# A change to a kernel

A Trainium2 kernel in raw Bass. Each change is traced through the code before it is run; then its result is given, and at the end why.

## The inputs

From the reference program:

~~~python
D_MODEL = 1024
BATCH = 1
SEQ = 512
DEPTH = 1
D_A = D_MODEL
CONV_A_WIDTH = 3
D_R = (D_MODEL * 5) // 4
N_RG_BLOCKS = 10
RG_BLOCK = D_R // N_RG_BLOCKS
CONV_R_WIDTH = 4
RG_C = 8.0
SPLITS = (D_A, 2 * D_A, 3 * D_A, 3 * D_A + D_R, 3 * D_A + 2 * D_R, 3 * D_A + 2 * D_R + D_MODEL)
D_IN = 3 * D_A + 2 * D_R + 2 * D_MODEL
N_EXPERTS = 16
N_GROUPS = 4
EXPERTS_PER_GROUP = N_EXPERTS // N_GROUPS
TOP_K = 2
D_FF_EXPERT = D_MODEL // 2
DN_ALPHA = (2.0 * DEPTH) ** 0.25
DN_BETA = (8.0 * DEPTH) ** -0.25
LN_EPS = 1e-5
kernel_name = 'hybrid_conv_rglru_grouped_moe_deepnorm'
_drawn_inputs = setup_inputs
def setup_inputs(seed: int = 0) -> dict:
    key = jax.random.key(seed)
    ks = jax.random.split(key, 24)
    def nrm(k, shape, scale):
        return jax.random.normal(k, shape, jnp.float32) * scale
    u = jax.random.uniform(ks[10], (DEPTH, D_R), jnp.float32, minval=0.9, maxval=0.999)
    p = u ** (1.0 / RG_C)
    rg_lambda = jnp.log(p) - jnp.log1p(-p)
    return {
        'x': nrm(ks[0], (BATCH, SEQ, D_MODEL), 1.0),
        'w_in': nrm(ks[1], (DEPTH, D_MODEL, D_IN), D_MODEL ** -0.5),
        'conv_a_w': nrm(ks[2], (DEPTH, CONV_A_WIDTH, D_A), CONV_A_WIDTH ** -0.5),
        'w_branch_a': nrm(ks[3], (DEPTH, D_A, D_MODEL), DN_BETA * D_A ** -0.5),
        'conv_r_w': nrm(ks[4], (DEPTH, CONV_R_WIDTH, D_R), CONV_R_WIDTH ** -0.5),
        'conv_r_b': nrm(ks[5], (DEPTH, D_R), 0.01),
        'w_rg_a': nrm(ks[6], (DEPTH, N_RG_BLOCKS, RG_BLOCK, RG_BLOCK), RG_BLOCK ** -0.5),
        'b_rg_a': nrm(ks[7], (DEPTH, N_RG_BLOCKS, RG_BLOCK), 0.01),
        'w_rg_x': nrm(ks[8], (DEPTH, N_RG_BLOCKS, RG_BLOCK, RG_BLOCK), RG_BLOCK ** -0.5),
        'b_rg_x': nrm(ks[9], (DEPTH, N_RG_BLOCKS, RG_BLOCK), 0.01),
        'rg_lambda': rg_lambda,
        'w_branch_r': nrm(ks[11], (DEPTH, D_R, D_MODEL), DN_BETA * D_R ** -0.5),
        'w_out': nrm(ks[12], (DEPTH, D_MODEL, D_MODEL), DN_BETA * D_MODEL ** -0.5),
        'ln1_g': 1.0 + nrm(ks[13], (DEPTH, D_MODEL), 0.02),
        'ln1_b': nrm(ks[14], (DEPTH, D_MODEL), 0.02),
        'w_router': nrm(ks[15], (D_MODEL, N_EXPERTS), D_MODEL ** -0.5),
        'b_router': nrm(ks[16], (N_EXPERTS,), 0.01),
        'w_exp_gate': nrm(ks[17], (DEPTH, N_EXPERTS, D_MODEL, D_FF_EXPERT), D_MODEL ** -0.5),
        'w_exp_up': nrm(ks[18], (DEPTH, N_EXPERTS, D_MODEL, D_FF_EXPERT), D_MODEL ** -0.5),
        'w_exp_down': nrm(ks[19], (DEPTH, N_EXPERTS, D_FF_EXPERT, D_MODEL), DN_BETA * D_FF_EXPERT ** -0.5),
        'ln2_g': 1.0 + nrm(ks[20], (DEPTH, D_MODEL), 0.02),
        'ln2_b': nrm(ks[21], (DEPTH, D_MODEL), 0.02),
    }
def setup_inputs(seed=0):
    import zlib
    import numpy as np
    out = dict(_drawn_inputs(seed))
    spreads = {}
    factors = {'b_rg_a': 84.043, 'b_rg_x': 32.393, 'ln2_g': 25.722, 'ln2_b': 23.947, 'conv_r_b': 2.717}
    for name, (base, spread) in spreads.items():
        noise = np.random.default_rng([zlib.crc32(name.encode()), seed]).standard_normal(out[name].shape)
        drawn = base * np.exp(spread * noise) if base else spread * noise
        out[name] = __import__('jax').numpy.asarray(drawn.astype(out[name].dtype))
    for name, factor in factors.items():
        out[name] = (out[name] * factor).astype(out[name].dtype)
    return out
~~~

## The kernel

This version passes the check below. Parts that the changes do not touch are left out, as marked.

~~~python
from contextlib import ExitStack
import concourse.bass as bass
from concourse import mybir
P = 128
F32 = mybir.dt.float32
F32R = mybir.dt.float32r
BF16 = mybir.dt.bfloat16
I32 = mybir.dt.int32
U32 = mybir.dt.uint32
ACT = mybir.ActivationFunctionType
ALU = mybir.AluOpType
AX = mybir.AxisListType.X
# ... lines 13 to 19 left out
        self.eng, self.sem, self.n = eng, sem, 0
    def link(self, ins):
        ins.then_inc(self.sem, 1)
        self.n = self.n + 1
        self.eng.wait_ge(self.sem, self.n)
# ... lines 25 to 30 left out
def trunk_moe(nc, x, w_in, conv_a_w, w_branch_a, conv_r_w, conv_r_b, w_rg_a, b_rg_a, w_rg_x, b_rg_x,
              rg_lambda, w_branch_r, w_out, ln1_g, ln1_b, w_router, b_router,
              w_exp_gate, w_exp_up, w_exp_down, ln2_g, ln2_b, out):
    _, S, D = x.shape
    DR = conv_r_b.shape[1]
    NE, DF = w_exp_gate.shape[1], w_exp_gate.shape[3]
    GRP = 4
    NG = NE // GRP
    KD, KR, KF = D // P, DR // P, DF // P
    TT = S // P
    ALPHA = 2.0 ** 0.25
    BLOCKS = NE + (2 * S - 1) // (P + 1)
    TRASH = S
# ... lines 44 to 64 left out
    x1d = nc.dram_tensor("x1d", (S + P, D), F32, kind="Internal").ap()
    acc = nc.dram_tensor("acc", (S + P, D), F32, kind="Internal").ap()
    tab = nc.dram_tensor("tab", (BLOCKS * P, 2), I32, kind="Internal").ap()
    with ExitStack() as ctx:
        base = (nc.sbuf_base + 31) // 32 * 32
        def at(name, kib, shape, dt=F32):
            return nc.alloc_sbuf_tensor_at(name, shape, dt, offset=base + int(kib * KIB))
        def sem(name):
            return ctx.enter_context(nc.semaphore(name))
# ... lines 74 to 102 left out
        x1 = at("x1", 186, [P, TT, D])
        ident = at("ident", 202, [P, P])
        before = at("before", 202.5, [P, P])
# ... lines 106 to 110 left out
        iota_e = at("iota_e", 204.9375, [P, NE])
        stat = at("stat", 206, [P, 48])
        dest = at("dest", 205.1875, [P, 2, TT], U32)
        ones_b = at("ones_b", 205.5, [P, P], BF16)
        before_b = at("before_b", 205.75, [P, P], BF16)
# ... lines 116 to 122 stand in the diff
        keys = at("keys", 205.34375, [P, 2, TT])
        tokid = at("tokid", 205.375, [P, TT, 2], BF16)
        r16 = [at(f"r16_{i}", 154 + 0.25 * i, [P, TT, NE]) for i in range(20)]
# ... lines 126 to 133 stand in the diff
        ln1_gb = at("ln1_gb", 96, [P, 2, D])
# ... lines 135 to 148 stand in the diff
        pairs = [ctx.enter_context(nc.psum_tensor(f"ps{n}", [P, 2, S], F32)) for n in "CDAB"]
        psC = pairs[0:2]
        psA, psB = ([pair[:, i, :] for i in range(2)] for pair in pairs[2:4])
        ps6 = [psC[0][:, 0, :], psC[0][:, 1, :], psC[1][:, 0, :], psC[1][:, 1, :], psB[0], psB[1]]
        back_ps = [pairs[2], pairs[2], pairs[0], pairs[1]]
# ... lines 154 to 157 left out
        masks = sem("masks")
        pool_step = sem("pool_step")
# ... lines 160 to 169 left out
        tile_done = sem("tile_done")
# ... lines 171 to 213 left out
        lmax_done = sem("lmax_done")
        exp_done = sem("exp_done")
        sel_done = sem("sel_done")
        pos_done = sem("pos_done")
        dest_done = sem("dest_done")
        plan_done = sem("plan_done")
        trash_zeroed = sem("trash_zeroed")
        tab_cleared = sem("tab_cleared")
        x1_stored = sem("x1_stored")
        acc_seeded = sem("acc_seeded")
# ... lines 224 to 226 left out
        pick_done = sem("pick_done")
# ... lines 228 to 231 left out
        e_landed = [sem(f"e_landed{s}") for s in range(6)]
        gu_hi = sem("gu_hi")
        gu_lo = sem("gu_lo")
        gu_used = sem("gu_used")
# ... lines 236 to 242 stand in the diff
        silu_done = sem("silu_done")
        h_done = sem("h_done")
        h_t = sem("h_t")
        h_h = sem("h_h")
        h_l = sem("h_l")
        y_evac = sem("y_evac")
        y_stored = sem("y_stored")
# ... lines 250 to 254 left out
        C_CR = lambda k, j: 3 * KD + k * KR + j
# ... lines 256 to 259 left out
        def load_expert(sp, b, s, expert=None, again=False):
# ... lines 261 to 276 left out
        def _(sp):
# ... lines 278 to 328 left out
            for n in range(HALVES * KD):
# ... lines 330 to 339 left out
                if n == 6:
                    for q, v in enumerate((ln1_g, ln1_b)):
                        sp.dma_start(ln1_gb[:, q, :], v.to_broadcast([P, D])).then_inc(ln1_landed, 16)
                if n in (7, 9, 11):
                    load_expert(sp, 0, (n - 1) // 2)
            for s in range(2):
                load_expert(sp, 1, s)
# ... lines 347 to 357 stand in the diff
            with sp.Fori(3, NE) as b:
                for s in range(4):
                    load_expert(sp, b, s, again=True)
# ... lines 361 to 365 left out
            more = sp.value_load(plan[0:1, 7:8], min_val=0, max_val=BLOCKS - NE)
            with sp.If(more > 0):
                with sp.Fori(0, more) as i:
# ... lines 369 to 371 left out
            for n, v in enumerate((ln2_g, ln2_b)):
                sp.dma_start(ln2_gb[:, n, :], v.to_broadcast([P, D])).then_inc(ln2_landed, 16)
            sp.wait_ge(y_stored, (more + NE) * 16)
            for t in range(TT):
                sp.dma_start(xa[:, t, :], acc[t * P:(t + 1) * P, :]).then_inc(got[t], 16)
# ... lines 377 to 381 left out
        def _(pool):
            nc.gpsimd.memset(ones[:], 1.0).then_inc(pool_step, 1)
            nc.gpsimd.memset(zero[:], 0.0).then_inc(pool_step, 1)
            nc.gpsimd.iota(iota_e[:], pattern=[[1, NE]], base=0, channel_multiplier=0,
                           allow_small_or_imprecise_dtypes=True).then_inc(pool_step, 1)
            nc.gpsimd.iota(slots[:], pattern=[[1, P]], base=0, channel_multiplier=0,
                           allow_small_or_imprecise_dtypes=True).then_inc(pool_step, 1)
            pool.wait_ge(pool_step, 4)
            nc.gpsimd.affine_select(out=ident[:], in_=ones[:], compare_op=ALU.is_equal, fill=0.0,
                                    base=0, pattern=[[-1, P]], channel_multiplier=1).then_inc(masks, 1)
            nc.gpsimd.affine_select(out=before[:], in_=ones[:], compare_op=ALU.is_gt, fill=0.0,
                                    base=0, pattern=[[1, P]], channel_multiplier=-1).then_inc(masks, 1)
            pool.wait_ge(masks, 2)
            nc.gpsimd.tensor_copy(before_b[:], before[:]).then_inc(masks, 1)
            nc.gpsimd.tensor_copy(ones_b[:], ones[:]).then_inc(masks, 1)
            for n in range(2):
                nc.gpsimd.iota(pick[:, n, :, 0], pattern=[[P, TT]], base=0,
                               channel_multiplier=1).then_inc(masks, 1)
            nc.gpsimd.iota(tokid[:, :, 0], pattern=[[0, TT]], base=0, channel_multiplier=1,
# ... lines 401 to 449 stand in the diff
                with pool.Fori(0, more) as i:
                    pool.wait_ge(y_stored, (i + NE) * 16)
                    pool.wait_ge(xe_t, i + NE)
# ... lines 453 to 460 stand in the diff
            for t in range(TT):
                pe.wait_ge(x_landed[t], 16)
                for k in range(KD):
                    mm = pe.transpose(pairs[t][:, k // 4, (k % 4) * P:(k % 4 + 1) * P],
                                      x1[:, t, k * P:(k + 1) * P], ident[:])
# ... lines 466 to 468 left out
            pe.transpose(psB[0][:, 0:NROW], rows[0:NROW, :], ident[0:NROW, 0:NROW]).then_inc(chan_t, 1)
# ... lines 470 to 478 left out
            def tile(N, p, bank, moving, K=KD, ready=None):
                pe.wait_ge(w_lo, N + 1)
                product(bank, (whi[p], wlo[p]), moving, K, ready).then_inc(tile_done, 1)
# ... lines 482 to 553 left out
            def warm(n, bank=psB[1]):
                for _ in range(n):
                    pe.matmul(bank, ehi[0][:, 0, 0:P], ehi[0][:, 0, :], start=True, stop=True)
# ... lines 557 to 580 left out
            warm(5)
            router(0)
            warm(3)
            x1_back(1)
            warm(5)
            router(1)
            warm(12)
            x1_back(2)
            warm(3)
            x1_back(3)
# ... lines 591 to 597 stand in the diff
                for q in range(t):
                    pe.matmul(psB[1][:, t * NE:(t + 1) * NE], ones_b[:], sel[:, q, :],
                              start=(q == 0), stop=False)
                pe.matmul(psB[1][:, t * NE:(t + 1) * NE], before_b[:], sel[:, t, :], start=(t == 0), stop=True)
            for q in range(TT):
# ... lines 603 to 615 stand in the diff
                for s in range(4):
                    if s % 2 == 0 and not first:
                        pe.wait_ge((silu_done, h_done)[s // 2], b)
# ... lines 619 to 633 left out
            def down(b, first=False):
                pe.wait_ge(h_l, b + 1)
                for s in range(2):
                    if not first:
                        pe.wait_ge(y_evac, b * 2 + (s - 1))
                    pe.wait_ge(d_lo, b * 2 + (s + 1))
                    for k in range(KF):
                        pe.matmul(psB[s], hT_hi[:, k, :], ehi[4 + s][:, k, :], start=(k == 0), stop=False)
                        pe.matmul(psB[s], hT_hi[:, k, :], elo[4 + s][:, k, :], start=False, stop=False)
                        mm = pe.matmul(psB[s], hT_lo[:, k, :], ehi[4 + s][:, k, :], start=False,
                                       stop=(k == KF - 1))
                    mm.then_inc(d_used, 1)
            warm(4, psB[0])
            for e in range(2):
                pe.wait_ge(by_done, e + 1)
                for t in range(TT):
# ... lines 650 to 670 stand in the diff
            down(NE - 1)
            pe.wait_ge(plan_done, 2)
# ... lines 673 to 679 stand in the diff
        @block.scalar
        def _(act):
            A = nc.scalar.activation
            def hi(N, p, K=KD, first=False):
                n, half = N
                act.wait_ge(w_landed[p], half * 16 + 16)
                if not first:
                    act.wait_ge(tile_done, n - 1)
                A(whi[p][:, 0:K, :], wst[p][:, 0:K, :], ACT.Copy).then_inc(w_hi, 1)
            for t in range(TT):
                act.wait_ge(xt_t, t + 1)
                A(xT_hi[:, :, t * P:(t + 1) * P], pairs[t][:].rearrange("p a (b c) -> p (a b) c", c=P),
                  ACT.Copy).then_inc(xt_hi, 1)
# ... lines 693 to 696 left out
            A(decay[:, 1, :], chan[:, C_LAM:C_LAM + KR], ACT.Abs).then_inc(decay_act, 1)
            act.wait_ge(decay_act, 1)
            A(decay[:, 2, :], decay[:, 1, :], ACT.Exp, scale=-1.0).then_inc(decay_act, 1)
            def conv_start(j, p, first=False):
                act.wait_ge(tile_done, j + 1)
# ... lines 702 to 705 left out
            def rg_round(j, p, first=False):
# ... lines 707 to 710 left out
                A(rg_hi[p][:], rg_st[p][:], ACT.Copy).then_inc(rgw_hi, 1)
# ... lines 712 to 743 left out
            with act.Fori(0, KD // 2) as i:
                for q in range(2):
                    j, m = 2 * i + q, 3 * q
                    N = lambda n: (6 * i + (N_A + m + n), 3 * i + (N_A + m + n) // 2)
                    act.wait_ge(tile_done, 6 * i + (N_A + m + 1))
                    act.wait_ge(v_done, j)
                    A(tmp[0][:], ps6[m], ACT.Copy).then_inc(c_read, 1)
# ... lines 751 to 754 left out
                    A(tmp[2][:], tmp[1][:], ACT.Identity, bias=0.0, scale=_col(chan, C_CA(2, 0), j)).then_inc(t_start, 1)
                    if q == 0:
                        A(tf[:, ds(i * QC, QC)], zf[:, ds(i * QC, QC)], ACT.Tanh, scale=-0.5)
                        A(zf[:, ds(i * QC, QC)], zf[:, ds(i * QC, QC)], ACT.Exp).then_inc(a_done, 1)
# ... lines 759 to 764 stand in the diff
                    act.wait_ge(tile_done, 2 * i + (N_BA + p + 1))
                    A(_tile(ya, 2 * i + p), psA[p], ACT.Copy).then_inc(ya_done, 1)
                    hi((2 * i + (N_BA + p + 2), i + (N_BA + p + 2) // 2), p)
                    if p == 0:
                        act.wait_ge(a_done, i + 1)
                        A(tf[:, ds(i * QC, QC)], tf[:, ds(i * QC, QC)], ACT.Sqrt).then_inc(sq_done, 1)
            act.wait_ge(bt_done, 4)
            with act.Fori(0, KR // 2) as i:
                for p in range(2):
                    j = 2 * i + p
                    act.wait_ge(tile_done, 2 * i + (N_YR + p + 1))
                    act.wait_ge(hg_done, 2 * i)
                    A(yr[p][:], psB[p], ACT.Copy).then_inc(y_sq, 1)
                    hi((2 * i + (N_YR + p + 2), i + (N_YR + p + 2) // 2), p)
                    act.wait_ge(y_q, j + 1)
                    A(tmp[2][:], tmp[1][:], ACT.Sigmoid, scale=GELU_S * GELU_A).then_inc(y_sig, 1)
            def hg_round(j):
                act.wait_ge(hg_done, j + 1)
                A(_tile(hg_hi, j), _tile(ibuf, j), ACT.Copy).then_inc(hg_h, 1)
            act.wait_ge(hg_done, KR)
            with act.Fori(0, KD // 2) as i:
                for p in range(2):
                    act.wait_ge(tile_done, 2 * i + (N_GA + p + 1))
                    act.wait_ge(m_done, 2 * i + p)
                    A(tmp[6][:], psA[p], ACT.Sigmoid).then_inc(ga_read, 1)
# ... lines 790 to 793 left out
            def gr(i, last):
                for p in range(2):
                    act.wait_ge(tile_done, 2 * i + (N_GR + p + 1))
                    A(_tile(sgr, 2 * i + p), psB[p], ACT.Sigmoid).then_inc(gr_read, 1)
# ... lines 798 to 817 left out
            def e_round_part(s, part):
                act.wait_ge(e_landed[s], 16)
                h = slice(2 * part, 2 * part + 2)
                ins = A(ehi[s][:, h, :], est[s][:, h, :], ACT.Copy)
# ... lines 822 to 827 left out
            for n in range(HALVES * KD):
                N, h, j = N_O + n, n // KD, n % KD
                act.wait_ge(tile_done, N + 1)
                if N + 2 < N_END:
                    q = (n + 2) % 3
                    act.wait_ge(w_landed[q], ((N_O // 2 if q < 2 else 0) + (n + 2) // 3 + 1) * 16)
                    A(whi[n % 2][:, 0:KD, :], wst[q][:, 0:KD, :], ACT.Copy).then_inc(w_hi, 1)
                A(yT[:, j, h * SH:(h + 1) * SH], psB[n % 2][:, 0:SH], ACT.Copy).then_inc(yT_done, 1)
# ... lines 836 to 841 left out
            act.wait_ge(tile_done, N_END)
# ... lines 843 to 850 left out
            act.wait_ge(lmax_done, 1)
            A(r16[1][:], r16[0][:], ACT.Exp).then_inc(exp_done, 1)
            def rows_round(b, first=False):
                act.wait_ge(xe_t, b + 1)
                if not first:
                    act.wait_ge(gu_used, b * 4)
                A(xe_hi[:], psC[0][:].rearrange("p a (k c) -> p (a k) c", c=P), ACT.Copy).then_inc(xe_h, 1)
            def silu(b, first=False):
# ... lines 859 to 861 left out
                A(sg[:], psA[0], ACT.Silu).then_inc(silu_done, 1)
            def hidden_round(b, first=False):
                act.wait_ge(h_t, b + 1)
# ... lines 865 to 880 stand in the diff
                rows_round(b + 1)
                e_round(b + 1, 2)
                e_round(b + 1, 3)
# ... lines 884 to 894 stand in the diff
            y_out(NE - 2, 0)
            hidden_round(NE - 1)
            e_round(NE - 1, 5)
            y_out(NE - 2, 1)
            for s in range(2):
                y_out(NE - 1, s)
            act.wait_ge(plan_done, 2)
            more = act.value_load(plan[0:1, 7:8], min_val=0, max_val=BLOCKS - NE)
            with act.If(more > 0):
                with act.Fori(0, more) as i:
# ... lines 905 to 908 left out
                    silu(b)
                    for s in range(2):
                        e_round(b, 4 + s)
# ... lines 912 to 918 stand in the diff
        @block.vector
        def _(dve):
            V = nc.vector
            chain = Chain(dve, dve_step)
            def lo(N, p, K=KD):
                dve.wait_ge(w_hi, N + 1)
                V.tensor_tensor(wlo[p][:, 0:K, :], wst[p][:, 0:K, :], whi[p][:, 0:K, :],
                                ALU.subtract).then_inc(w_lo, 1)
            for t in range(TT):
                dve.wait_ge(xt_hi, t + 1)
                V.tensor_tensor(xT_lo[:, :, t * P:(t + 1) * P],
                                pairs[t][:].rearrange("p a (b c) -> p (a b) c", c=P),
                                xT_hi[:, :, t * P:(t + 1) * P], ALU.subtract).then_inc(xt_lo, 1)
# ... lines 932 to 934 left out
            V.tensor_copy(chan[:, 0:NROW], psB[0][:, 0:NROW]).then_inc(chan_ready, 1)
            lo(1, 1)
            dve.wait_ge(decay_act, 2)
            e, s1, s2, acc = (decay[:, n, :] for n in (2, 3, 4, 5))
# ... lines 939 to 951 left out
            def rg_rest(j, p):
                dve.wait_ge(rgw_hi, j + 1)
                V.tensor_tensor(rg_lo[p][:], rg_st[p][:], rg_hi[p][:], ALU.subtract).then_inc(rgw_lo, 1)
            def conv_rest(j, p):
                dve.wait_ge(xc_start, j + 1)
                for k in (2, 1, 0):
                    d = 3 - k
                    ins = V.scalar_tensor_tensor(xc[p][:, d:S], psA[p][:, 0:S - d], _col(chan, C_CR(k, 0), j),
# ... lines 960 to 1083 left out
            def e_rest_part(s, part):
                dve.wait_ge(gu_hi, s + 1)
                h = slice(2 * part, 2 * part + 2)
                ins = V.tensor_tensor(elo[s][:, h, :], est[s][:, h, :], ehi[s][:, h, :], ALU.subtract)
                if part == 1:
                    ins.then_inc(gu_lo, 1)
            def residual(t):
                dve.wait_ge(y_t, t + 1)
                for h in range(2):
                    ins = V.scalar_tensor_tensor(x1[:, t, h * S:(h + 1) * S], x1[:, t, h * S:(h + 1) * S],
# ... lines 1094 to 1098 left out
            def variance(u, n, count, eps=LN_EPS):
                dve.wait_ge(stats_done, count)
                for v in range(u, u + n):
                    ins = V.bn_aggr(stat[:, 24 + 2 * v:26 + 2 * v],
                                    stat[:, 12 * v:12 * v + 12].rearrange("p (a c) -> p a c", c=6))
                chain.link(ins)
                for v in range(u, u + n):
                    ins = V.tensor_scalar(stat[:, 28 + v:29 + v], stat[:, 25 + 2 * v:26 + 2 * v], eps, 0.25,
                                          ALU.add, ALU.mult)
                ins.then_inc(var_done, 1)
            def rstd(u, n, count):
                dve.wait_ge(std_done, count)
                chain.link(V.reciprocal(stat[:, 32 + u:32 + u + n], stat[:, 30 + u:30 + u + n]))
                for v in range(u, u + n):
                    ins = V.scalar_tensor_tensor(stat[:, 34 + v:35 + v], stat[:, 32 + v:33 + v],
# ... lines 1114 to 1117 left out
            def scale_rows(row, src, u, gb, done):
                chain.link(V.scalar_tensor_tensor(row, src, stat[:, 24 + 2 * u:25 + 2 * u], gb[:, 0, :],
                                                  ALU.subtract, ALU.mult))
                V.scalar_tensor_tensor(row, row, stat[:, 38 + u:39 + u], gb[:, 1, :],
                                       ALU.mult, ALU.add).then_inc(done, 1)
            for n in range(HALVES * KD):
                if N_O + n + 2 < N_END:
                    dve.wait_ge(w_hi, N_O + n + 3)
                    V.tensor_tensor(wlo[n % 2][:, 0:KD, :], wst[(n + 2) % 3][:, 0:KD, :],
                                    whi[n % 2][:, 0:KD, :], ALU.subtract).then_inc(w_lo, 1)
# ... lines 1128 to 1138 left out
            for u in range(2):
                scale_rows(x1[:, u, :], x1[:, u, :], u, ln1_gb, x1_done)
            for u in range(2):
                residual(2 + u)
                dve.wait_ge(res_done, 3 + u)
                moments(_halves(x1[:, 2 + u, :], S), u)
            variance(0, 2, 8)
            rstd(0, 2, 2)
            for u in range(2):
                scale_rows(x1[:, 2 + u, :], x1[:, 2 + u, :], u, ln1_gb, x1_done)
            dve.wait_ge(x1_done, TT)
            for s in (2, 3, 4):
# ... lines 1151 to 1206 stand in the diff
            chain.link(ins)
            dve.wait_ge(pos_done, 1)
            cnt, ext, inc, bb = (r16[n][:, 0, :] for n in (9, 10, 11, 12))
            pos, row = r16[13], r16[14]
            at_pos = psB[1][:, 0:TT * NE].rearrange("p (t e) -> p t e", e=NE)
            for e in range(2):
                V.tensor_tensor(keys[:, e, :], keys[:, e, :], at_pos[:, :, e], ALU.add).then_inc(key_done, 1)
            for e in range(2):
                dve.wait_ge(key_done, e + 1)
                for t in range(TT):
                    ins = V.tensor_scalar(chosen_by[:, e, t, :], slots[:], keys[:, e, t:t + 1], None, ALU.is_equal)
                ins.then_inc(by_done, 1)
            V.tensor_copy(pos[:], at_pos)
            chain.link(V.tensor_copy(cnt, psB[1][:, TT * NE:(TT + 1) * NE]))
            for e in range(2):
                dve.wait_ge(pick_t, e + 1)
                V.tensor_scalar(pick0[:, e:e + 1], psA[e][:, 0:1], psA[e][:, 1:2],
                                None, ALU.add).then_inc(pick_done, 1)
            chain.link(V.tensor_scalar(ext, cnt, float(P), None, ALU.is_gt))
            for n in range(2, TT):
                chain.link(V.scalar_tensor_tensor(ext, cnt, float(n * P), ext, ALU.is_gt, ALU.add))
            chain.link(V.tensor_tensor_scan(inc, ones[:, 0:NE], ext, 0.0, ALU.mult, ALU.add))
            tt(bb, inc, ext, ALU.subtract)
            tt(bb, bb, iota_e[:], ALU.subtract)
            V.tensor_scalar(row[:], pos[:], float(P), None, ALU.is_ge)
            chain.link(V.tensor_scalar(bb, bb, float(P), float((NE - 1) * P), ALU.mult, ALU.add))
# ... lines 1233 to 1246 stand in the diff
            chain.link(V.tensor_scalar(owner, owner, float(NE - 1), None, ALU.min))
            chain.link(V.tensor_copy(plan[:, 0:more_n], owner))
            V.tensor_copy(plan[:, 7:8], inc[:, NE - 1:NE]).then_inc(plan_done, 2)
            e_rest(0, 5)
            def rows_rest(b):
                dve.wait_ge(xe_h, b + 1)
                V.tensor_tensor(xe_lo[:], psC[0][:].rearrange("p a (k c) -> p (a k) c", c=P), xe_hi[:],
                                ALU.subtract).then_inc(xe_l, 1)
            def hidden(b, first=False):
# ... lines 1256 to 1259 left out
                V.tensor_tensor(hb[:], sg[:], psA[1], ALU.mult).then_inc(h_done, 1)
            def hidden_rest(b):
                dve.wait_ge(h_h, b + 1)
                V.tensor_tensor(hT_lo[:], psC[1][:, 0, :].rearrange("p (k c) -> p k c", c=P), hT_hi[:],
                                ALU.subtract).then_inc(h_l, 1)
            rows_rest(0)
            def turn(b, prev=True, first=False):
                e_rest(b + 1, 0)
                e_rest(b + 1, 1)
                hidden(b, first)
                rows_rest(b + 1)
                e_rest(b + 1, 2)
                e_rest(b + 1, 3)
                if prev:
                    e_rest(b, 4)
                    e_rest(b, 5)
                hidden_rest(b)
# ... lines 1277 to 1338 left out
~~~

## The check

Each version is built for the chip and then run in the instruction-level simulator with its race detector on. The run must end, and the outputs must be finite and agree with the reference within bounds. A version can fail by a data race, a semaphore race, a deadlock, NaN or inf, wrong values, a read of memory that it has not written, or a refusal by the build. The simulator fills memory that was never written with NaN and refuses most reads of bytes that still belong to an earlier tile.

## Change 1, to the kernel above

~~~diff
--- before.py
+++ after.py
@@ -116,7 +116,7 @@
         slots = at("slots", 206.25, [P, P], BF16)
         pick = at("pick", 206.5, [P, 2, TT, 2], I32)
         lists = at("lists", 206.625, [P, BLOCKS, 2], I32)
-        vacant = at("vacant", 207, [P, BLOCKS, 2], I32)
+        vacant = at("vacant", 102.5, [P, P, 2], I32)
         plan = at("plan", 205.25, [P, 8], I32)
         pick0 = at("pick0", 205.28125, [P, 2], U32)
         cur = at("cur", 205.3125, [P, 2], I32)
@@ -126,8 +126,8 @@
         r4 = [at(f"r4_{i}", 159.5 + 0.0625 * i, [P, TT, NG]) for i in range(8)]
         r1 = [at(f"r1_{i}", 160 + 0.015625 * 2 * i, [P, TT]) for i in range(16)]
         sel = at("sel", 161, [P, TT, NE], BF16)
-        r6 = at("r6", 161.25, [P, TT, NG, 6])
-        onehot = at("onehot", 155.25, [P, 2, TT, NE])
+        won_e = at("won_e", 162, [P, TT * NG, 12])
+        won_g = at("won_g", 161.25, [P, TT, 12])
         chosen = at("chosen", 155.75, [P, 2, TT, NE])
         rowsum = at("rowsum", 161.75, [P, 2, TT])
         x1T = at("x1T", 138, [P, TT, KD, P])
@@ -135,14 +135,14 @@
         est = [at(f"est{s}", 8 * s, [P, 4, DF]) for s in range(6)]
         ehi = [at(f"ehi{s}", o, [P, 4, DF], F32R) for s, o in enumerate([48, 56, 64, 72, 108, 170])]
         elo = [at(f"elo{s}", o, [P, 4, DF], F32R) for s, o in enumerate([80, 88, 96, 116, 124, 178])]
-        xe = at("xe", 138, [P, D])
+        xe = [at("xe0", 138, [P, D]), at("xe1", 132, [P, D])]
         xe_hi = at("xe_hi", 142, [P, KD, P], F32R)
         xe_lo = at("xe_lo", 146, [P, KD, P], F32R)
         sg = at("sg", 150, [P, DF])
         hb = at("hb", 152, [P, DF])
         hT_hi = at("hT_hi", 154, [P, KF, P], F32R)
         hT_lo = at("hT_lo", 156, [P, KF, P], F32R)
-        yb = at("yb", 158, [P, D])
+        yb = [at("yb0", 158, [P, D]), at("yb1", 104, [P, D])]
         ln2_gb = at("ln2_gb", 162, [P, 2, D])
         chosen_by = at("chosen_by", 152, [P, 2, TT, P], BF16)
         xa = at("xa", 0, [P, TT, D])
@@ -236,7 +236,8 @@
         d_hi = sem("d_hi")
         d_lo = sem("d_lo")
         d_used = sem("d_used")
-        xe_landed = sem("xe_landed")
+        xe_landed = [sem(f"xe_landed{p}") for p in range(2)]
+        more_landed = sem("more_landed")
         xe_t = sem("xe_t")
         xe_h = sem("xe_h")
         xe_l = sem("xe_l")
@@ -347,11 +348,9 @@
             for t in range(TT):
                 sp.wait_ge(x1_done, t + 1)
                 sp.dma_start(x1d[t * P:(t + 1) * P, :], x1[:, t, :]).then_inc(x1_stored, 16)
+            for t in range(TT):
+                sp.dma_start(acc[t * P:(t + 1) * P, :], x1[:, t, :]).then_inc(acc_seeded, 16)
             for s in range(2, 6):
-                if s == 5:
-                    sp.wait_ge(xe_landed, 16)
-                    for t in range(TT):
-                        sp.dma_start(acc[t * P:(t + 1) * P, :], x1[:, t, :]).then_inc(acc_seeded, 16)
                 load_expert(sp, 1, s)
             for s in range(4):
                 load_expert(sp, 2, s)
@@ -401,49 +400,50 @@
                            allow_small_or_imprecise_dtypes=True).then_inc(masks, 1)
             nc.gpsimd.iota(tokid[:, :, 1], pattern=[[P, TT]], base=0, channel_multiplier=0,
                            allow_small_or_imprecise_dtypes=True).then_inc(masks, 1)
-            nc.gpsimd.iota(vacant[:, :, 0], pattern=[[0, BLOCKS]], base=TRASH,
-                           channel_multiplier=1).then_inc(masks, 1)
+            nc.gpsimd.iota(vacant[:, :, 0], pattern=[[1, P]], base=TRASH,
+                           channel_multiplier=0).then_inc(masks, 1)
             nc.gpsimd.memset(vacant[:, :, 1], 0).then_inc(masks, 1)
             pool.wait_ge(masks, 10)
+            pool.wait_ge(tile_done, 20)
+            pool.dma_start(tab.rearrange("(b p) w -> b p w", p=P), vacant[0:BLOCKS]).then_inc(tab_cleared, 16)
             for dram in (acc, x1d):
                 pool.dma_start(dram[S:S + P, :], zero[:]).then_inc(trash_zeroed, 16)
-            pool.dma_start(tab.rearrange("(b p) w -> p b w", p=P), vacant[:]).then_inc(tab_cleared, 16)
             pool.wait_ge(tab_cleared, 16)
             pool.wait_ge(trash_zeroed, 32)
-            def gather(idx, most=S - 1):
-                pool.indirect_dma_start(out=xe[:], out_offset=None, in_=x1d,
+            def gather(b, idx, most=S - 1):
+                pool.indirect_dma_start(out=xe[b % 2][:], out_offset=None, in_=x1d,
                                         in_offset=bass.IndirectOffsetOnAxis(ap=idx, axis=0),
-                                        bounds_check=most, oob_is_err=False).then_inc(xe_landed, 16)
-            def scatter_add(idx, n_before):
-                pool.wait_ge(y_evac, n_before * 2 + 2)
-                if not (isinstance(n_before, int) and n_before == 0):
-                    pool.wait_ge(y_stored, n_before * 16)
+                                        bounds_check=most, oob_is_err=False).then_inc(xe_landed[b % 2], 16)
+            def scatter_add(b, idx):
+                pool.wait_ge(y_evac, b * 2 + 2)
+                if b > 0:
+                    pool.wait_ge(y_stored, b * 16)
                 pool.sem_inc(pool_step, 1)
                 pool.indirect_dma_start(out=acc, out_offset=bass.IndirectOffsetOnAxis(ap=idx, axis=0),
-                                        in_=yb[:], in_offset=None, compute_op=ALU.add).then_inc(y_stored, 16)
+                                        in_=yb[b % 2][:], in_offset=None, compute_op=ALU.add).then_inc(y_stored, 16)
             pool.wait_ge(x1_stored, 16 * TT)
             pool.wait_ge(pick_done, 1)
-            gather(pick0[:, 0:1])
+            gather(0, pick0[:, 0:1])
+            pool.wait_ge(pick_done, 2)
+            gather(1, pick0[:, 1:2])
             pool.wait_ge(dest_done, 1)
             for n in range(2):
                 for t in range(TT):
                     pool.indirect_dma_start(
                         out=tab, out_offset=bass.IndirectOffsetOnAxis(ap=dest[:, n, t:t + 1], axis=0),
                         in_=pick[:, n, t, :], in_offset=None).then_inc(scat, 16)
-                if n == 0:
-                    pool.wait_ge(xe_t, 1)
-                    pool.wait_ge(pick_done, 2)
-                    gather(pick0[:, 1:2])
             pool.wait_ge(scat, 16 * 2 * TT)
             pool.dma_start(lists[:], tab.rearrange("(b p) w -> p b w", p=P)).then_inc(lists_landed, 16)
             pool.wait_ge(lists_landed, 16)
-            pool.wait_ge(acc_seeded, 16 * TT)
             for b in range(2, NE):
-                pool.wait_ge(xe_t, b)
-                gather(lists[:, b, 0:1].bitcast(U32))
-                scatter_add(lists[:, b - 2, 0:1].bitcast(U32), b - 2)
-            for b in range(NE - 2, NE):
-                scatter_add(lists[:, b, 0:1].bitcast(U32), b)
+                pool.wait_ge(xe_t, b - 1)
+                gather(b, lists[:, b, 0:1].bitcast(U32))
+                if b == 2:
+                    pool.wait_ge(acc_seeded, 16 * TT)
+                if b >= 4:
+                    scatter_add(b - 4, lists[:, b - 4, 0:1].bitcast(U32))
+            for b in range(NE - 4, NE):
+                scatter_add(b, lists[:, b, 0:1].bitcast(U32))
             pool.wait_ge(plan_done, 2)
             more = pool.value_load(plan[0:1, 7:8], min_val=0, max_val=BLOCKS - NE)
             with pool.If(more > 0):
@@ -453,8 +453,15 @@
                     pool.dma_start(cur[:], tab[ds(i * P + NE * P, P), :]).then_inc(cur_landed, 16)
                     pool.wait_ge(cur_landed, i * 16 + 16)
                     pool.sem_inc(pool_step, 1)
-                    gather(cur[:, 0:1].bitcast(U32), None)
-                    scatter_add(cur[:, 0:1].bitcast(U32), i + NE)
+                    pool.indirect_dma_start(out=xe[0][:], out_offset=None, in_=x1d,
+                                            in_offset=bass.IndirectOffsetOnAxis(ap=cur[:, 0:1].bitcast(U32), axis=0)
+                                            ).then_inc(more_landed, 16)
+                    pool.wait_ge(y_evac, i * 2 + (2 * NE + 2))
+                    pool.wait_ge(y_stored, (i + NE) * 16)
+                    pool.sem_inc(pool_step, 1)
+                    pool.indirect_dma_start(out=acc, out_offset=bass.IndirectOffsetOnAxis(ap=cur[:, 0:1].bitcast(U32),
+                                                                                          axis=0),
+                                            in_=yb[0][:], in_offset=None, compute_op=ALU.add).then_inc(y_stored, 16)
         @block.tensor
         def _(pe):
             pe.wait_ge(masks, 2)
@@ -591,7 +598,7 @@
             router(2)
             warm(2)
             router(3)
-            warm(30)
+            warm(9)
             pe.wait_ge(sel_done, 1)
             pe.wait_ge(masks, 8)
             for t in range(TT):
@@ -603,13 +610,13 @@
                 mm = pe.matmul(psB[1][:, TT * NE:(TT + 1) * NE], ones_b[:], sel[:, q, :],
                                start=(q == 0), stop=(q == TT - 1))
             mm.then_inc(pos_done, 1)
-            def rows_t(b):
-                pe.wait_ge(xe_landed, b * 16 + 16)
+            def rows_t(b, p, landed, count):
+                pe.wait_ge(landed, count)
                 if not (isinstance(b, int) and b == 0):
                     pe.wait_ge(xe_l, b)
                 for k in range(KD):
                     mm = pe.transpose(psC[0][:, k // 4, (k % 4) * P:(k % 4 + 1) * P],
-                                      xe[:, k * P:(k + 1) * P], ident[:])
+                                      xe[p][:, k * P:(k + 1) * P], ident[:])
                 mm.then_inc(xe_t, 1)
             def gate_up(b, first=False):
                 pe.wait_ge(xe_l, b + 1)
@@ -650,21 +657,25 @@
                     mm = pe.matmul(psA[e][:, 0:2], chosen_by[:, e, t, :], tokid[:, t, :],
                                    start=(t == 0), stop=(t == TT - 1))
                 mm.then_inc(pick_t, 1)
-            warm(24, psB[0])
-            rows_t(0)
+            warm(14, psB[0])
+            rows_t(0, 0, xe_landed[0], 16)
             warm(9, psB[0])
             gate_up(0, first=True)
-            rows_t(1)
+            rows_t(1, 1, xe_landed[1], 16)
             hidden_t(0, first=True)
             gate_up(1)
-            rows_t(2)
+            rows_t(2, 0, xe_landed[0], 32)
             down(0, first=True)
             hidden_t(1)
-            with pe.Fori(2, NE - 1) as b:
+            def turn(b, p, landed, count):
                 gate_up(b)
-                rows_t(b + 1)
+                rows_t(b + 1, p, landed, count)
                 down(b - 1)
                 hidden_t(b)
+            with pe.Fori(1, NE // 2 - 1) as i:
+                turn(2 * i, 1, xe_landed[1], i * 16 + 16)
+                turn(2 * i + 1, 0, xe_landed[0], i * 16 + 32)
+            turn(NE - 2, 1, xe_landed[1], NE // 2 * 16)
             gate_up(NE - 1)
             down(NE - 2)
             hidden_t(NE - 1)
@@ -673,7 +684,7 @@
             more = pe.value_load(plan[0:1, 7:8], min_val=0, max_val=BLOCKS - NE)
             with pe.If(more > 0):
                 with pe.Fori(0, more) as i:
-                    rows_t(i + NE)
+                    rows_t(i + NE, 0, more_landed, i * 16 + 16)
                     gate_up(i + NE)
                     hidden_t(i + NE)
                     down(i + NE)
@@ -759,6 +770,7 @@
                     hi(N(4), m % 2)
                     act.wait_ge(u_done, j + 1)
                     A(_tile(u_hi, j), tmp[3][:], ACT.Copy).then_inc(u_h, 1)
+            act.wait_ge(tab_cleared, 16)
             act.wait_ge(trash_zeroed, 32)
             with act.Fori(0, KD // 2) as i:
                 for p in range(2):
@@ -865,16 +877,16 @@
                 if not first:
                     act.wait_ge(d_used, b * 2)
                 A(hT_hi[:], psC[1][:, 0, :].rearrange("p (k c) -> p k c", c=P), ACT.Copy).then_inc(h_h, 1)
-            def y_out(b, s, first=False):
+            def y_out(b, s):
                 act.wait_ge(d_used, b * 2 + (s + 1))
-                if first:
+                if b < 2:
                     act.wait_ge(lists_landed, 16)
                 else:
-                    act.wait_ge(y_stored, b * 16)
-                A(yb[:, s * DF:(s + 1) * DF], psB[s], ACT.Copy,
+                    act.wait_ge(y_stored, b * 16 - 16)
+                A(yb[b % 2][:, s * DF:(s + 1) * DF], psB[s], ACT.Copy,
                   scale=lists[:, b, 1:2].bitcast(F32)).then_inc(y_evac, 1)
             rows_round(0, first=True)
-            def turn(b, prev=True, first=False, first_prev=False):
+            def turn(b, prev=True, first=False):
                 e_round(b + 1, 0)
                 e_round(b + 1, 1)
                 silu(b, first)
@@ -884,11 +896,10 @@
                 for s in range(2):
                     if prev:
                         e_round(b, 4 + s)
-                        y_out(b - 1, s, first_prev)
+                        y_out(b - 1, s)
                 hidden_round(b, first)
             turn(0, prev=False, first=True)
-            turn(1, first_prev=True)
-            for b in range(2, NE - 1):
+            for b in range(1, NE - 1):
                 turn(b)
             silu(NE - 1)
             e_round(NE - 1, 4)
@@ -912,7 +923,7 @@
                     hidden_round(b)
                     act.wait_ge(d_used, b * 2 + 2)
                     act.wait_ge(y_stored, b * 16)
-                    A(yb[:], pairs[3][:].rearrange("p a s -> p (a s)"), ACT.Copy,
+                    A(yb[0][:], pairs[3][:].rearrange("p a s -> p (a s)"), ACT.Copy,
                       scale=lists[:, ds(b, 1), 1].bitcast(F32)).then_inc(y_evac, 2)
             for t in range(TT):
                 _std(act, 2 + t, var_done, std_done, stat, t % 2, 1)
@@ -1151,56 +1162,39 @@
                 e_rest(0, s)
             dve.wait_ge(small_landed, 32)
             def b16(v):
-                return v[:].unsqueeze(2).to_broadcast([P, TT, NE])
+                return v.unsqueeze(2).to_broadcast([P, TT, NE])
             def tt(o, a, b, op):
                 chain.link(V.tensor_tensor(o, a, b, op))
             def red(o, a, op):
                 chain.link(V.tensor_reduce(o, a, AX, op))
             ex, iota3 = r16[1], iota_e[:].unsqueeze(1).to_broadcast([P, TT, NE])
+            lb, inside = r16[2], r16[4]
+            def beats(o, v):
+                o = o[:].rearrange("p g (a b) -> p g a b", b=4)
+                for d, mine, other in ((1, o[:, :, 0:3, 0], o[:, :, 0:3, 3]),
+                                       (2, o[:, :, 0:2, 1], o[:, :, 1:3, 2]),
+                                       (3, o[:, :, 0:1, 2], o[:, :, 2:3, 1])):
+                    V.tensor_tensor(mine, v[:, :, 0:4 - d], v[:, :, d:4], ALU.is_ge)
+                    ins = V.tensor_tensor(other, v[:, :, d:4], v[:, :, 0:4 - d], ALU.is_gt)
+                chain.link(ins)
+            def fours(v):
+                return v[:].rearrange("p t (g e) -> p (t g) e", e=GRP)
             dve.wait_ge(logit_done, TT)
-            tt(r16[0][:], psB[0][:, 0:TT * NE].rearrange("p (t e) -> p t e", e=NE),
+            tt(lb[:], psB[0][:, 0:TT * NE].rearrange("p (t e) -> p t e", e=NE),
                brow[:].unsqueeze(1).to_broadcast([P, TT, NE]), ALU.add)
-            red(r1[0][:], r16[0][:], ALU.max)
-            V.tensor_tensor(r16[0][:], r16[0][:], b16(r1[0]), ALU.subtract).then_inc(lmax_done, 1)
+            red(r1[0][:], lb[:], ALU.max)
+            V.tensor_tensor(r16[0][:], lb[:], b16(r1[0][:]), ALU.subtract).then_inc(lmax_done, 1)
+            beats(won_e, fours(lb))
+            red(r16[3][:].rearrange("p t e -> p (t e)"), won_e[:].rearrange("p g (e c) -> p (g e) c", c=3), ALU.add)
+            chain.link(V.tensor_scalar(inside[:], r16[3][:], 1.5, None, ALU.is_ge))
             dve.wait_ge(exp_done, 1)
-            red(r1[1][:], ex[:], ALU.add)
-            chain.link(V.reciprocal(r1[2][:], r1[1][:]))
-            pr = r16[2]
-            tt(pr[:], ex[:], b16(r1[2]), ALU.mult)
-            g4 = pr[:].rearrange("p t (g e) -> p t g e", e=GRP)
-            score = r4[0]
-            V.tensor_tensor(r6[:, :, :, 0:3], g4[:, :, :, 0:3], g4[:, :, :, 1:4], ALU.add)
-            V.tensor_tensor(r6[:, :, :, 3:5], g4[:, :, :, 0:2], g4[:, :, :, 2:4], ALU.add)
-            tt(r6[:, :, :, 5:6], g4[:, :, :, 0:1], g4[:, :, :, 3:4], ALU.add)
-            red(score[:], r6[:], ALU.max)
-            def first_of(o, idx, vals, width, best, scratch):
-                bb = best[:].unsqueeze(2).to_broadcast([P, TT, width])
-                it = iota_e[:, 0:width].unsqueeze(1).to_broadcast([P, TT, width])
-                tt(scratch, vals, bb, ALU.is_lt)
-                chain.link(V.scalar_tensor_tensor(scratch, scratch, 99.0, it, ALU.mult, ALU.add))
-                red(idx[:], scratch, ALU.min)
-                tt(o, it, idx[:].unsqueeze(2).to_broadcast([P, TT, width]), ALU.is_equal)
-            red(r1[3][:], score[:], ALU.max)
-            first_of(r4[2][:], r1[4], score[:], NG, r1[3], r4[3][:])
-            pm, pw = r16[3], r16[4]
-            gm = r4[2][:].unsqueeze(3).to_broadcast([P, TT, NG, GRP])
-            V.tensor_scalar(r4[4][:], r4[2][:], -1.0, None, ALU.add)
-            tt(pw[:].rearrange("p t (g e) -> p t g e", e=GRP), g4, gm, ALU.mult)
-            tt(pm[:].rearrange("p t (g e) -> p t g e", e=GRP), pw[:].rearrange("p t (g e) -> p t g e", e=GRP),
-               r4[4][:].unsqueeze(3).to_broadcast([P, TT, NG, GRP]), ALU.add)
-            red(r1[5][:], pm[:], ALU.max)
-            oh1, oh2 = (onehot[:, n] for n in range(2))
-            first_of(oh1, r1[6], pm[:], NE, r1[5], chosen[:, 0])
-            chain.link(V.scalar_tensor_tensor(pm[:], oh1, -4.0, pm[:], ALU.mult, ALU.add))
-            red(r1[7][:], pm[:], ALU.max)
-            first_of(oh2, r1[8], pm[:], NE, r1[7], chosen[:, 0])
-            V.tensor_tensor(sel[:], oh1, oh2, ALU.add).then_inc(sel_done, 1)
-            tt(r1[9][:], r1[5][:], r1[7][:], ALU.add)
-            chain.link(V.reciprocal(r1[10][:], r1[9][:]))
-            dve.wait_ge(masks, 6)
-            for n in range(2):
-                chain.link(V.scalar_tensor_tensor(pick[:, n, :, 1].bitcast(F32), r1[5 + 2 * n][:], 1.0 / ALPHA, r1[10][:],
-                                                  ALU.mult, ALU.mult))
+            tt(r16[5][:], ex[:], inside[:], ALU.mult)
+            red(r4[0][:].rearrange("p t g -> p (t g)"), fours(r16[5]), ALU.add)
+            beats(won_g, r4[0])
+            red(r4[1][:].rearrange("p t g -> p (t g)"), won_g[:].rearrange("p t (g c) -> p (t g) c", c=3), ALU.add)
+            V.scalar_tensor_tensor(sel[:].rearrange("p t (g e) -> p (t g) e", e=GRP),
+                                   r4[1][:].rearrange("p t g -> p (t g)").unsqueeze(2).to_broadcast([P, TT * NG, GRP]),
+                                   2.5, fours(inside), ALU.is_ge, ALU.mult).then_inc(sel_done, 1)
             dve.wait_ge(sel_done, 1)
             for e in range(2):
                 ins = V.tensor_scalar(keys[:, e, :], sel[:, :, e], -1000.0, 1000.0, ALU.mult, ALU.add)
@@ -1233,14 +1227,27 @@
             tt(row[:], row[:], bb.unsqueeze(1).to_broadcast([P, TT, NE]), ALU.mult)
             tt(row[:], row[:], pos[:], ALU.add)
             chain.link(V.scalar_tensor_tensor(row[:], iota3, float(P), row[:], ALU.mult, ALU.add))
+            chain.link(V.scalar_tensor_tensor(row[:], row[:], 1.0, sel[:], ALU.add, ALU.mult))
+            V.tensor_reduce(rowsum[:, 0, :], row[:], AX, ALU.max)
+            red(r1[1][:], row[:], ALU.add)
+            chain.link(V.tensor_tensor(rowsum[:, 1, :], r1[1][:], rowsum[:, 0, :], ALU.subtract))
+            chain.link(V.tensor_scalar(dest[:], rowsum[:], -1.0, None, ALU.add))
+            paid = [r16[6], r16[7]]
+            tt(r16[8][:], ex[:], sel[:], ALU.mult)
+            tt(r16[3][:], row[:], b16(rowsum[:, 0, :]), ALU.is_equal)
+            tt(paid[0][:], r16[8][:], r16[3][:], ALU.mult)
+            tt(paid[1][:], r16[8][:], paid[0][:], ALU.subtract)
             for n in range(2):
-                ins = V.tensor_tensor(chosen[:, n], onehot[:, n], row[:], ALU.mult)
-            chain.link(ins)
-            red(rowsum[:], chosen[:], ALU.add)
-            V.tensor_copy(dest[:], rowsum[:]).then_inc(dest_done, 1)
+                V.tensor_reduce(r1[5 + n][:], paid[n][:], AX, ALU.add)
+            red(r1[7][:], r16[8][:], ALU.add)
+            chain.link(V.reciprocal(r1[8][:], r1[7][:]))
+            dve.wait_ge(masks, 6)
+            for n in range(2):
+                ins = V.scalar_tensor_tensor(pick[:, n, :, 1].bitcast(F32), r1[5 + n][:], 1.0 / ALPHA, r1[8][:],
+                                             ALU.mult, ALU.mult)
+            ins.then_inc(dest_done, 1)
             more_n = BLOCKS - NE
             below, owner = chosen[:].rearrange("p a t e -> p (a t) e")[:, 0:more_n], rowsum[:].rearrange("p a t -> p (a t)")[:, 0:more_n]
-            dve.wait_ge(dest_done, 1)
             tt(below, inc.unsqueeze(1).to_broadcast([P, more_n, NE]),
                iota_e[:, 0:more_n].unsqueeze(2).to_broadcast([P, more_n, NE]), ALU.is_le)
             red(owner, below, ALU.add)
~~~

### Trace

1. Hunks in order.
- `vacant` moves to 102.5 KiB as `[P, P, 2]`, 1024 bytes.
- `r6` and `onehot` go; `won_e` (162) and `won_g` (161.25) come.
- `xe` becomes two buffers at 138 and 132; `yb` two at 158 and 104.
- `xe_landed` becomes two semaphores; `more_landed` is new.
- SP seeds `acc` earlier and drops its `xe_landed` wait.
- Pool: new iota pattern, `tile_done` wait, table clear from `vacant[0:BLOCKS]`, `gather` and `scatter_add` by parity, scatter lagging by four, and a rewritten overflow loop.
- PE: fewer `warm` calls, `rows_t` with explicit buffer and count, loop unrolled by two.
- ACT: a `tab_cleared` wait, `y_out` by parity.
- DVE: routing by pairwise wins; `dest` and `pick` computed later; `dest_done` wait removed.

2. Table clear. BLOCKS = 16 + 1023//129 = 23. `tab.rearrange("(b p) w -> b p w", p=P)` is [23,128,2], and `vacant[0:BLOCKS]` is the same shape on 23 partitions. The iota now gives TRASH + column, so row b*128+p holds 512+p, as before. Both fields are written before `pool.wait_ge(masks, 10)`, and the increments still number ten.

3. Does anything overwrite `vacant` while the DMA reads it? It spans 102.5 to 103.5, inside `ln1_gb` (96 to 104). The `ln1_gb` load comes at n == 6 of the w_out phase, after ACT has passed `act.wait_ge(tab_cleared, 16)` in front of the branch-a tiles. Tenants of the first phases are in left-out lines. Can the new `pool.wait_ge(tile_done, 20)` deadlock with that ACT wait? The branch-a phase lies behind the convolution, gate and 24 A tiles, so 20 is reached without ACT passing it. `zero` is also read later now, still covered by ACT's `trash_zeroed` wait for what follows that point.

4. Layout of routing scratch. `won_e` is 16*12*4 = 768 bytes, 162 to 162.75; `won_g` is 192 bytes, 161.25 to 161.4375; `sel` ends at 161.125 and `rowsum` starts at 161.75. `ln2_gb` at 162 is loaded only after SP reads `plan`. `chosen` (155.75 to 156.25) equals `r16[7]` and `r16[8]`, which now carry `paid[1]` and the selected weights. `below` writes there. Its last readers are the `paid` reductions and `red(r1[7][:], r16[8][:], ALU.add)`, the last linked; VectorE is strict FIFO, and the later linked reciprocal adds another wait. No overlap in time remains.

5. Does `beats` fill all twelve entries correctly? With flat index 4a+b and element index//3: d=1 mine 0,4,8 are elements 0,1,2; other 3,7,11 are 1,2,3. d=2 mine 1,5 are 0,1; other 6,10 are 2,3. d=3 mine 2 is element 0; other 9 is element 3. Every index 0..11 is written once, so there is no unwritten read. `is_ge` for the lower and `is_gt` for the higher gives ties to the lower index, so wins are 3,2,1,0. `1.5` keeps the top two; `2.5` keeps the winning group.

6. Group score: `ex * inside` summed over four gives the top-two exponentials, the old maximum pair sum without the common softmax factor. Views: `fours` is [P,16,4], the reductions write [P,64] and [P,16]. `sel` is (group wins >= 2.5) * inside, bf16 zeros and ones. Up to the write of `sel`, each dependent read of a VectorE result follows a linked instruction; the unlinked `r16[0]` result is read only by ACT after `lmax_done`.

7. Destinations. `row` becomes (row+1)*sel: two distinct positive values per token, under 2945, exact in fp32. Max and sum minus max give both; `dest` subtracts 1. Slot 0 is now the higher row rather than the higher probability; does the weight follow? `paid[0]` masks by `row == rowsum[:, 0]`, `paid[1]` is the remainder, and `pick[:, n, :, 1]` uses `r1[5 + n]`, so pairs match. Normalisation by `r1[7]` is the old sum without the common softmax factor. `dest_done` sits on the last `pick` write, after `dest` was linked.

8. Removed `dve.wait_ge(dest_done, 1)`: it kept `owner` (in `rowsum`) from being written under the copy to `dest`. The new `dest` write is linked, and the later read of `rowsum[:, 0, :]` is inside a linked `tt`. Closed.

9. Gathers. `gather(0)` and `gather(1)` use `pick0` indices, all token numbers, so both `xe` buffers are fully written; later skipped rows (index 512+p above S-1) keep finite leftovers with weight 0. Gather b waits `xe_t` b-1, which is `rows_t(b-2)`, the last reader of that parity. b=2 waits 1, b=9 waits 8, b=15 waits 14. The same wait proves gather b-2 landed, so only one DMA per semaphore is in flight. The Trainium skill's DMA page warns of two DMAs sharing a semaphore; that does not arise here.

10. PE counts. Blocks 0,1,2 wait 16, 16, 32. Fori i=1: block 3 waits odd 32, block 4 even 48. i=4: block 9 odd 80 (fifth), block 10 even 96 (sixth). i=6: block 13 odd 112, block 14 even 128. The last turn: block 15 odd 128, the eighth. Turns run 2..13 then 14, matching the old range.

11. Scatters. b=4 issues scatter 0, b=15 issues 11, the tail 12..15. Each waits `y_evac` 2b+2 and `y_stored` 16b, so they are serial. `y_out(b)` waits `y_stored` 16(b-1), meaning scatter b-2 finished with that `yb`. For b<2 it waits `lists_landed`; later blocks get that through Pool. `yb0` overlays `rowsum`, `sel` and `r4`, but `y_out(0)` needs `d_used`, thus `h_l`, which DVE raises after the plan.

12. Deadlock? ACT turn k needs gather k+1 and, for `y_out(k-1)`, scatter k-3. Pool at b=k+1 waits `xe_t` k from PE turn k-2, then `y_evac` 2(k-3)+2 from ACT turn k-2. Both are earlier. k=3: scatter 0 needs `y_evac` 2 from turn 1. Tail: `y_out(15)` needs scatter 13, which needs `y_out(13)` in turn 14. No cycle.

13. SP. Seeding follows all `x1_done`; Pool waits `acc_seeded` 64 at b==2, before scatter 0. Did the dropped wait protect `est[5]`? `xe_landed` implied nothing about `e_rest(0, 5)`, which runs after the plan, so `load_expert`'s own left-out wait must.

14. Overflow. `more_landed` i*16+16 matches one gather per trip; `y_evac` 2i+34 equals 2(i+16)+2; ACT writes `yb[0]` after `y_stored` b*16. `xe[0]` is free by `xe_t` i+NE. Trash rows of `x1d` are zeroed.

15. New regions 132 to 136 and 104 to 108: `elo[4]` ends at 132, `xe0` starts at 138, `elo[2]` ends at 104, `ehi[4]` starts at 108. Older tenants are left out; first writes follow routing, long after the projections. `warm(14, psB[0])` follows `sel_done`, after DVE read the logits.

16. Weighing: no fault on the printed lines. The riskiest new access is the DMA read of `vacant` at 102.5, closed by `act.wait_ge(tab_cleared, 16)`, with residual risk in unseen early tenants. The forecast is a pass.

Verdict before the run: it passes the check (chance of passing: 83 in 100).

### Result

The version passed the check. It also gave the right result on a Trainium2 chip.

## Why change 1 passed

A near version deadlocked:

~~~text
DeadlockException: Deadlock detected!
simulate(): machine quiescent with 6 timeline(s) still parked — deadlock:
  The program has branches, so an instruction said to be still to come may never run.
  Core 0: PL is stuck at I-744 (RegisterMove, just before kernel.py:432): dest_done (Sem170) is 1 and must be >= 2. Everything found on this core that adds to it has run; DVE I-5589 (TensorScalarPtr, kernel.py:1246) is the last in program order.
  Core 0: SP is stuck at I-583 (DMACopy, kernel.py:276): gu_lo (Sem191) is 10 and must be >= 11. DVE I-5630 (TensorTensor, kernel.py:1094) adds 1 on each pass of its loop, and DVE is stuck in that loop at I-5646; 7 more instructions would add to it.
[cut]
~~~

From that version to this one:

~~~diff
--- before.py
+++ after.py
@@ -427,5 +427,5 @@
             pool.wait_ge(pick_done, 2)
             gather(1, pick0[:, 1:2])
-            pool.wait_ge(dest_done, 2)
+            pool.wait_ge(dest_done, 1)
             for n in range(2):
                 for t in range(TT):
~~~

Hunk 17 moves the only increment of `dest_done`. The loop `for n in range(2)` builds two `pick` weight writes, but `ins.then_inc(dest_done, 1)` stands after it, so the semaphore ends at 1. Hunk 6 keeps `pool.wait_ge(dest_done, 1)` in front of the table scatters, and that count can be met. The placement also covers the data: `dest` is written by a linked instruction earlier, and both `pick` writes precede or carry the increment on VectorE, whose queue the skill pages call strict FIFO.

The near version differs only in waiting for 2. Its message says `dest_done (Sem170) is 1 and must be >= 2`, that everything found that adds to it has run, and that DVE I-5589 (TensorScalarPtr) is the last, likely the second `pick` write. Pool parks at I-744, so neither the scatters nor the load of `lists` is issued and no gather from block 2 on follows. SP's wait at I-583 for `gu_lo` 11, with 10 present, is likely downstream of that.

The deciding rule, that a wait must not exceed the increments that will run, comes from the code and the message.

The trace in hindsight. The forecast was right. Step 7 came nearest: "`dest_done` sits on the last `pick` write". It places the single increment after both payload writes, but no step sets that total of 1 beside Pool's wait of 1, the count the near version breaks.

All steps survive the recount. Gather counts 16 to 128 per parity, scatter targets and the twelve `beats` entries agree with the code.

Step 3 on early tenants of 102.5, step 13 on `est[5]` ("left-out wait must") and step 15 on older tenants rest on left-out lines. The checker pass and the right chip result remove the doubt for the runs made, without showing which unseen line protects those bytes.

To carry over. When a change moves a semaphore's increment out of or after a loop, count the increments that actually run and compare them with every wait on that semaphore, as well as checking that the last increment follows all the data the waiter reads.
